# A change to a kernel

A Trainium2 kernel in Tile. Each change is traced through the code before it is run; then its result is given, and at the end why.

## The inputs

From the reference program:

~~~python
D_MODEL = 1024
BATCH = 1
SEQ = 1024
DEPTH = 1
N_MIXERS = 2
N_HYENA_LAYERS = (DEPTH + N_MIXERS - 1) // N_MIXERS
N_NA_LAYERS = DEPTH // N_MIXERS
GRID_W = 64
RMS_EPS = 1e-6
HY_SHORT_CONV = 3
HY_EMB_DIM = 33
HY_N_BANDS = (HY_EMB_DIM - 1) // 2
HY_FILTER_WIDTH = 64
HY_FAST_DECAY_PCT = 0.3
HY_SLOW_DECAY_PCT = 1.5
HY_DECAY_TARGET = 1e-2
NA_HEADS = 16
NA_HEAD_DIM = D_MODEL // NA_HEADS
NA_KH = 8
NA_KW = 16
FFN_HIDDEN = -(-8 * D_MODEL // (3 * 256)) * 256
kernel_name = "hybrid_hyena_natten_encoder"
_drawn_inputs = setup_inputs
def setup_inputs(seed: int = 0) -> dict:
    key = jax.random.key(seed)
    ks = iter(jax.random.split(key, 40))
    nrm = lambda shape, scale: scale * jax.random.normal(next(ks), shape, jnp.float32)
    D, F, NH, NN = D_MODEL, FFN_HIDDEN, N_HYENA_LAYERS, N_NA_LAYERS
    base_decay = jnp.abs(jnp.linspace(math.log(HY_DECAY_TARGET) / HY_SLOW_DECAY_PCT,
                                      math.log(HY_DECAY_TARGET) / HY_FAST_DECAY_PCT, D, dtype=jnp.float32))
    return {
        "x": nrm((BATCH, SEQ, D), 1.0),
        "norm_mix": 1.0 + nrm((DEPTH, D), 0.02),
        "norm_ffn": 1.0 + nrm((DEPTH, D), 0.02),
        "norm_final": 1.0 + nrm((D,), 0.02),
        "hy_w_in": nrm((NH, D, 3 * D), D ** -0.5),
        "hy_b_in": nrm((NH, 3 * D), 0.02),
        "hy_conv_w": nrm((NH, HY_SHORT_CONV, 3 * D), HY_SHORT_CONV ** -0.5),
        "hy_conv_b": nrm((NH, 3 * D), 0.02),
        "hy_f_w1": nrm((NH, HY_EMB_DIM, HY_FILTER_WIDTH), HY_EMB_DIM ** -0.5),
        "hy_f_b1": nrm((NH, HY_FILTER_WIDTH), 0.02),
        "hy_f_w2": nrm((NH, HY_FILTER_WIDTH, HY_FILTER_WIDTH), HY_FILTER_WIDTH ** -0.5),
        "hy_f_b2": nrm((NH, HY_FILTER_WIDTH), 0.02),
        "hy_f_w3": nrm((NH, HY_FILTER_WIDTH, HY_FILTER_WIDTH), HY_FILTER_WIDTH ** -0.5),
        "hy_f_b3": nrm((NH, HY_FILTER_WIDTH), 0.02),
        "hy_f_freq": 1.0 + nrm((NH, HY_FILTER_WIDTH), 0.02),
        "hy_f_wout": nrm((NH, HY_FILTER_WIDTH, 2 * D), HY_FILTER_WIDTH ** -0.5),
        "hy_decay": base_decay * (1.0 + nrm((NH, 2, D), 0.05)),
        "hy_skip": nrm((NH, D), 0.5),
        "hy_w_out": nrm((NH, D, D), D ** -0.5),
        "hy_b_out": nrm((NH, D), 0.02),
        "na_w_qkv": nrm((NN, D, 3 * D), D ** -0.5),
        "na_b_qkv": nrm((NN, 3 * D), 0.02),
        "na_rpb": nrm((NN, NA_HEADS, 2 * NA_KH - 1, 2 * NA_KW - 1), 0.02),
        "na_w_o": nrm((NN, D, D), D ** -0.5),
        "na_b_o": nrm((NN, D), 0.02),
        "ffn_w_gate": nrm((DEPTH, D, F), D ** -0.5),
        "ffn_w_up": nrm((DEPTH, D, F), D ** -0.5),
        "ffn_w_down": nrm((DEPTH, F, D), F ** -0.5),
    }
def setup_inputs(seed=0):
    import zlib
    import numpy as np
    out = dict(_drawn_inputs(seed))
    spreads = {}
    factors = {'norm_mix': 3.148,
     'norm_ffn': 12.898,
     'norm_final': 8.961,
     'hy_b_in': 3.52,
     'hy_conv_b': 3.364,
     'hy_f_b1': 8.0,
     'hy_f_b2': 8.0,
     'hy_f_b3': 8.0,
     'hy_f_freq': 8.0,
     'hy_decay': 3.354,
     'hy_b_out': 22.552}
    for name, (base, spread) in spreads.items():
        noise = np.random.default_rng([zlib.crc32(name.encode()), seed]).standard_normal(out[name].shape)
        drawn = base * np.exp(spread * noise) if base else spread * noise
        out[name] = __import__('jax').numpy.asarray(drawn.astype(out[name].dtype))
    for name, factor in factors.items():
        out[name] = (out[name] * factor).astype(out[name].dtype)
    return out
~~~

## The kernel

This version passes the check below. Parts that the changes do not touch are left out, as marked.

~~~python
from contextlib import ExitStack
import numpy as np
import concourse.bass as bass
import concourse.tile as tile
from concourse import mybir
from concourse.masks import make_identity
from concourse._compat import with_exitstack
F32 = mybir.dt.float32
F32R = mybir.dt.float32r
AF = mybir.ActivationFunctionType
ALU = mybir.AluOpType
AX = mybir.AxisListType
D = 1024
L = 1024
F = 2816
P = 128
NB = 8
TCKW = dict(schedule_with_timeline_sim=True)
POS = (0, 1, 3, 6, 4, 5, 7, 2)
KAPPA = float(np.sqrt(0.5))
EPS = 1e-6
MAGIC = 12582912.0
INV2PI = float(np.float32(1.0 / (2.0 * np.pi)))
PI_IN = float(np.nextafter(np.float32(np.pi), np.float32(0)))
def _two_pi_parts():
    c1 = np.float32(6.28125)
    rest = 2.0 * np.pi - float(c1)
    c2 = np.float32(np.round(rest * 2.0**21) / 2.0**21)
    c3 = np.float32(rest - float(c2))
    return float(c1), float(c2), float(c3)
def constants():
    m = np.arange(P)
    j = np.arange(NB)
    k = np.arange(P)
    n = NB * m[:, None] + j[None, :]
    num = (2 * k + 1)[None, None, :] * n[:, :, None]
    ang = np.pi * (num % 4096) / 2048.0
    c, s = np.cos(ang), np.sin(ang)
    fwd = np.stack([c, -s, s], axis=1).astype(np.float32)
    ct = np.transpose(c, (2, 1, 0)) / 1024.0
    st = np.transpose(s, (2, 1, 0)) / 1024.0
    inv = np.stack([ct, -st], axis=1).astype(np.float32)
    f32 = np.float32
    t = (np.arange(L, dtype=f32) / f32(L - 1)).astype(f32)
    w = (f32(2.0 * np.pi) * np.arange(L, dtype=f32) / f32(L)).astype(f32)
    b0, b1 = f32(1e-4), f32(15.0)
    step = (np.arange(16, dtype=f32) / f32(15)).astype(f32)
    bands = (b0 * (f32(1.0) - step) + b1 * step).astype(f32)
    bands[-1] = b1
    bw = (bands[None, :] * w[:, None]).astype(f32).astype(np.float64)
    feat = np.concatenate([t[:, None], np.cos(bw), -np.sin(bw)], axis=1).astype(f32)
    order = (NB * m[None, :] + j[:, None]).reshape(-1)
    fp = feat[order].T
    feat2 = np.concatenate([fp[:, :512], fp[:, 512:]], axis=0)
    negt = -t[n]
    return {
        "fwd": np.ascontiguousarray(fwd),
        "inv": np.ascontiguousarray(inv),
        "feat": np.ascontiguousarray(feat2),
        "negt": np.ascontiguousarray(negt),
    }
@with_exitstack
def hyena_ffn_kernel(ctx: ExitStack, tc: tile.TileContext, a: dict, out: bass.AP):
    nc = tc.nc
    V, S, G, T = nc.vector, nc.scalar, nc.gpsimd, nc.tensor
    xv = a["x"][0].rearrange("(m j) d -> m j d", j=NB)
    ov = out[0].rearrange("(m j) d -> m j d", j=NB)
    TERMS = ((0, 0), (0, 1), (1, 0))
    sb = ctx.enter_context(tc.tile_pool(name="sb", bufs=1))
    ps = ctx.enter_context(tc.tile_pool(name="ps", bufs=2, space=bass.MemoryType.PSUM))
    def mm_psum(name):
        return ps.tile([P, 1024], F32, tag="mm", name=name)
    def cv_psum(name):
        return ps.tile([P, 1024], F32, tag="cv", name=name)
    def slot(tag, name, shape=(1024,), dt=F32):
        return sb.tile([P, *shape], dt, tag=tag, name=name)
    def small(name, *shape, tag=None, bufs=1, dt=F32):
        return sb.tile([P, *shape], dt, tag=tag or name, name=name, bufs=bufs)
    def load(dst, src):
        return nc.sync.dma_start(dst, src).ins
    def split(hi, lo, src, eng=None):
        S.copy(hi, src)
        (eng or V).tensor_tensor(lo, src, hi.bitcast(F32), ALU.subtract)
    u2 = [
        [slot(f"u{part}{th}", f"u{part}{th}", (NB, 512), F32R) for th in range(2)]
        for part in "hl"
    ]
    def gemm(pt, w, k, first, last, halves=(0, 1)):
        for ti, (wi, ui) in enumerate(TERMS):
            for h in halves:
                T.matmul(
                    pt[:, h * 512 : (h + 1) * 512],
                    w[wi],
                    u2[ui][h][:, k, :],
                    start=first and ti == 0,
                    stop=last and ti == len(TERMS) - 1,
                )
    def split_dma(hi, lo, src):
        S.copy(hi, src)
        S.activation(lo, hi.bitcast(F32), AF.Copy, scale=-1.0)
        G.dma_start(lo.bitcast(F32), src, accum_op=ALU.add)
    def split_y(i, src, eng=None):
        for th in range(2):
            split(u2[0][th][:, i, :], u2[1][th][:, i, :], src[:, th * 512 : (th + 1) * 512], eng)
    ident = small("ident", P)
    make_identity(nc, ident)
    ones = small("ones", 1)
    V.memset(ones, 1.0)
    warm = small("warm", 1)
    S.sqrt(warm, ones)
    def rstd_of(ss, n, nm):
        w = small(nm, 4 * n, tag=f"rs{n}", bufs=2)
        sc, rt, r0, q = (w[:, i * n : (i + 1) * n] for i in range(4))
        V.tensor_scalar(sc, ss, 1.0 / D, EPS, ALU.mult, ALU.add)
        S.sqrt(rt, sc)
        V.reciprocal(r0, rt)
        V.scalar_tensor_tensor(q, sc, -0.5, r0, ALU.mult, ALU.mult)
        V.tensor_tensor(q, q, r0, ALU.mult)
        V.scalar_tensor_tensor(r0, q, 1.5, r0, ALU.add, ALU.mult)
        return r0
    def transpose_in(j, xn):
        pt = cv_psum(f"tp{j}")
        for k in range(NB):
            T.transpose(pt[:, k * P : (k + 1) * P], xn[:, k * P : (k + 1) * P], ident)
        th, js = j // 4, slice(j % 4 * P, (j % 4 + 1) * P)
        split(u2[0][th][:, :, js], u2[1][th][:, :, js], pt.rearrange("p (k m) -> p k m", k=NB))
    def twice(src):
        n, w = src.shape
        return src.rearrange("n (o w) -> n o w", o=1).broadcast_to([n, 2, w])
    c1, c2, c3 = _two_pi_parts()
    w_raw, w_hl = {}, {}
    w_count = [0]
    def w_load(n, tag="wt"):
        wt = slot(tag, f"wt{n}", (NB, P))
        load(wt, a["hy_w_in"][0][:, n * P : (n + 1) * P].rearrange("(k p) c -> p k c", p=P))
        w_raw[n] = wt
    def w_split(n):
        whl = slot(f"whl{w_count[0] % 2}", f"whl{n}", (2, NB, P), F32R)
        w_count[0] += 1
        split_dma(whl[:, 0], whl[:, 1], w_raw.pop(n))
        w_hl[n] = whl[:, 0], whl[:, 1]
    z_psum = {}
    def project(n, ks, halves=(0, 1)):
        if n not in z_psum:
            z_psum[n] = mm_psum(f"z{n}")
        for k in ks:
            gemm(z_psum[n], [x[:, k, :] for x in w_hl[n]], k, k == 0, k == NB - 1, halves)
    cols = small("cols", 120)
    cols2 = small("cols2", 12)
    beta = small("beta", 24)
    edge = small("edge", 24, 2)
    negt = small("negt", NB)
    sums = small("sums", NB)
    fwd01 = slot("fwd01", "fwd01", (2, NB, P))
    fwd = [fwd01[:, 0], fwd01[:, 1], slot("fwd2", "fwd2", (NB, P))]
    inv = slot("inv", "inv", (2, NB, P))
    mc = slot("ct_g", "mc")
    feat, w1, w2 = mc[0:66, 0:512], mc[0:66, 512:640], mc[:, 640:768]
    w3 = mc[:, 768:1024].rearrange("p (h c) -> p h c", h=2)
    rr = slot("ct_d", "rr")
    r1, r2 = rr[0:120, 0:128], rr[0:12, 128:256]
    G.memset(mc[:, 512:1024], 0.0)
    ark = slot("ab_d", "ark", (2, 1024))
    hnn = slot("ab_g", "hnn", (2, 1024))
    gmix = slot("x0", "gmix")
    xs = []
    for jp in range(4):
        xt = slot(("gg0", "gg1", "ss", "cr")[jp], f"xt{jp}", (2, 1024))
        xs += [xt[:, 0], xt[:, 1]]
    def gload(dst, src):
        G.dma_start(dst, src)
    hyena = ExitStack()
    hyena.enter_context(
        tc.manual_schedule(
            engines={
                mybir.EngineType.PE,
                mybir.EngineType.DVE,
                mybir.EngineType.Activation,
                mybir.EngineType.Pool,
                mybir.EngineType.SP,
            }
        )
    )
    load(xs[0], xv[:, 0, :])
    load(gmix, a["norm_mix"].partition_broadcast(P)[:, 0, :])
    load(xs[1], xv[:, 1, :])
    w_load(16)
    load(xs[2], xv[:, 2, :])
    load(xs[3], xv[:, 3, :])
    w_load(8, "hs")
    for q in range(4, 8):
        load(xs[q], xv[:, q, :])
    for i, nm in enumerate(("hy_f_freq", "hy_f_b1", "hy_f_b2", "hy_f_b3")):
        gload(r2[i : i + 1, :].rearrange("n (o w) -> n o w", o=2), twice(a[nm]))
    gload(r2[4:12, :], a["hy_skip"][0].rearrange("(n p) -> n p", p=P))
    gload(feat, a["feat"])
    for h in range(2):
        c = slice(h * 64, (h + 1) * 64)
        gload(w1[h * 33 : (h + 1) * 33, c], a["hy_f_w1"][0])
    def more_small_loads():
        for h in range(2):
            c = slice(h * 64, (h + 1) * 64)
            gload(w2[c, c], a["hy_f_w2"][0])
        for h in range(2):
            c = slice(h * 64, (h + 1) * 64)
            gload(w3[c, h, :].rearrange("n (o w) -> n o w", o=2), twice(a["hy_f_w3"][0]))
        gload(r1[0:24, :], a["hy_b_in"][0].rearrange("(n p) -> n p", p=P))
        gload(r1[24:96, :], a["hy_conv_w"][0].rearrange("w (n p) -> (w n) p", p=P))
        gload(r1[96:120, :], a["hy_conv_b"][0].rearrange("(n p) -> n p", p=P))
        gload(negt, a["negt"])
    xns = {}
    def norm_a(j, eng):
        junk = slot("sT", f"jk{j}")
        S.activation(junk, xs[j], AF.Square, accum_out=sums[:, j : j + 1])
        xn = xns[j] = slot(("s0", "s1", "xz", "vz")[j % 4], f"xn{j}")
        if eng is G:
            G.tensor_tensor(xn, xs[j], gmix, ALU.mult)
        rs = rstd_of(sums[:, j : j + 1], 1, f"ra{j}")
        if eng is G:
            V.tensor_scalar(xn, xn, rs, None, ALU.mult)
        else:
            V.scalar_tensor_tensor(xn, xs[j], rs, gmix, ALU.mult, ALU.mult)
    def norm_b(j):
        transpose_in(j, xns[j])
    def filter_params():
        pc = cv_psum("pc2")
        T.transpose(pc[:, 0:12], r2, ident[0:12, 0:12])
        V.tensor_copy(cols2, pc[:, 0:12])
    def conv_params():
        pc = cv_psum("pc1")
        T.transpose(pc[:, 0:120], r1, ident[0:120, 0:120])
        V.tensor_copy(cols, pc[:, 0:120])
        bi, cw = cols[:, 0:24], [cols[:, 24 + 24 * i : 48 + 24 * i] for i in range(3)]
        V.tensor_tensor(beta, cw[0], cw[1], ALU.add)
        V.tensor_tensor(beta, beta, cw[2], ALU.add)
        V.tensor_tensor(beta, beta, bi, ALU.mult)
        V.tensor_tensor(beta, beta, cols[:, 96:120], ALU.add)
        V.scalar_tensor_tensor(edge[:, :, 0], cw[0], -1.0, bi, ALU.mult, ALU.mult)
        V.scalar_tensor_tensor(edge[:, :, 1], cw[2], -1.0, bi, ALU.mult, ALU.mult)
    mlp_psum = {}
    def mlp_mm(li):
        hin = (feat, hnn[:, 0, 0:512], hnn[:, 1, 0:512])[li]
        pm = mlp_psum[li] = cv_psum(f"pmlp{li}")
        if li < 2:
            T.matmul(pm[:, 0:512], w1 if li == 0 else w2, hin, start=True, stop=True)
        else:
            for h in range(2):
                T.matmul(pm[:, h * 512 : (h + 1) * 512], w3[:, h, :], hin, start=True, stop=True)
    def mlp_angle(li):
        n = 1024 if li == 2 else 512
        ar, kq = ark[:, 0, 0:n], ark[:, 1, 0:n]
        V.tensor_scalar(
            ar, mlp_psum[li][:, 0:n], cols2[:, li + 1 : li + 2], cols2[:, 0:1], ALU.add, ALU.mult
        )
        V.tensor_scalar(kq, ar, INV2PI, MAGIC, ALU.mult, ALU.add)
        V.tensor_scalar(kq, kq, MAGIC, None, ALU.subtract)
        for cc in (c1, c2, c3):
            V.scalar_tensor_tensor(ar, kq, -cc, ar, ALU.mult, ALU.add)
        V.tensor_scalar(ar, ar, PI_IN, -PI_IN, ALU.min, ALU.max)
    def mlp_sin(li):
        n = 1024 if li == 2 else 512
        hn = (hnn[:, 0, 0:512], hnn[:, 1, 0:512], hnn[:, 0, :])[li]
        S.activation(hn, ark[:, 0, 0:n], AF.Sin)
        if li == 2:
            S.copy(hs, hn)
            V.tensor_tensor(hs[64:128], hn[64:128], hs[64:128].bitcast(F32), ALU.subtract)
    yd = ctx.enter_context(tc.tile_pool(name="yd", bufs=1, space=bass.MemoryType.DRAM))
    xb = yd.tile([P, NB, 1024], F32, tag="xb", name="xb")
    ydram = [yd.tile([P, 1024], F32, tag=f"yd{i}", name=f"yd{i}") for i in range(NB - 2)]
    def weights_of(n):
        return (cols[:, 24 + 24 * i + n : 25 + 24 * i + n] for i in range(3))
    def conv_base(z, n):
        _, w1_, _ = weights_of(n)
        S.activation(z, z_psum[n], AF.Identity, bias=beta[:, n : n + 1], scale=w1_)
    def conv_rest(z, n):
        w0, _, w2_ = weights_of(n)
        pt = z_psum.pop(n)
        for o, i, w in (
            (z[:, 128:1024], pt[:, 0:896], w0),
            (z[:, 0:896], pt[:, 128:1024], w2_),
            (z[:, 1:128], pt[:, 896:1023], w0),
# ... lines 282 to 287 left out
    def tap_buf():
        if not tap_bufs:
            two = slot("gg0", "taps", (2, 1024))
            tap_bufs.extend([two[:, 0], two[:, 1], slot("ct_g", "tap2")])
        n_tap[0] += 1
        return tap_bufs[(n_tap[0] - 1) % 3]
    second = {}
    def conv_dma(z, n):
        w0, _, w2_ = weights_of(n)
        pt = z_psum.pop(n)
        ta, tb = tap_buf(), tap_buf()
        S.activation(ta[:, 128:1024], pt[:, 0:896], AF.Copy, scale=w0)
        S.activation(ta[:, 1:128], pt[:, 896:1023], AF.Copy, scale=w0)
        S.copy(ta[:, 0:1], edge[:, n, 0:1])
        G.dma_start(z, ta, accum_op=ALU.add)
        S.activation(tb[:, 0:896], pt[:, 128:1024], AF.Copy, scale=w2_)
        S.activation(tb[:, 896:1023], pt[:, 1:128], AF.Copy, scale=w2_)
        S.copy(tb[:, 1023:1024], edge[:, n, 1:2])
        second[n] = z, tb
    def second_tap(n):
        z, tb = second.pop(n)
        G.dma_start(z, tb, accum_op=ALU.add)
    def ab_tiles(tag, nm):
        ab = slot(tag, nm + "ab", (2, 2, 4, P))
        return ab[:, 0], ab[:, 1]
    def butterfly(av, bv, o, nm, packed=False):
        a23 = av[:, :, 3:1:-1] if packed else av[:, :, 2:4]
        b3 = 2 if packed else 3
        b2 = 3 if packed else 2
        om, op_ = (ALU.add, ALU.subtract) if packed else (ALU.subtract, ALU.add)
        of = o.rearrange("p r q c -> p (r q) c")
        af = av.rearrange("p r q c -> p (r q) c")
        bf = bv.rearrange("p r q c -> p (r q) c")
        ct = slot("ct_d", nm + "ct", (8, P))
        cc = ct[:, 0:4].rearrange("p (r q) c -> p r q c", r=2)
        uu, vv = ct[:, 4:6], ct[:, 6:8]
        d0, d1 = (3, 2) if packed else (2, 3)
        d1s = av[:, ::-1, d1]
        b2s = bv[:, ::-1, b2]
        steps = [
            (cc, av[:, :, 0:2], a23, ALU.add),
            (a23, av[:, :, 0:2], a23, ALU.subtract),
            (uu, bv[:, :, 1], bv[:, :, b3], om),
            (vv, bv[:, :, 1], bv[:, :, b3], op_),
            (o[:, :, 0], cc[:, :, 0], cc[:, :, 1], ALU.add),
            (o[:, :, 4], cc[:, :, 0], cc[:, :, 1], ALU.subtract),
            (of[:, 3:16:12], av[:, :, d0], d1s, ALU.add),
            (of[:, 7:12:4], av[:, :, d0], d1s, ALU.subtract),
            (af[:, 0:6:5], bv[:, :, 0], b2s, ALU.add),
            (af[:, 1:5:3], bv[:, :, 0], b2s, ALU.subtract),
# ... lines 338 to 340 left out
        for n, (dst, x, y, op) in enumerate(steps):
            V.tensor_tensor(dst, x, y, op)
            yield n
        for q, kap in ((1, KAPPA), (5, -KAPPA)):
            V.scalar_tensor_tensor(
                o[:, :, q : q + 2], bv[:, :, 0:2], kap, av[:, :, 0:2], ALU.mult, ALU.add
            )
    def run(steps, n=None):
        for x in steps:
            if x == n:
                return
    def first_level(pt, av, bv, r):
        ar, br = (t[:, r].rearrange("p j c -> p (j c)") for t in (av, bv))
        S.copy(br, pt[:, 512:1024])
        V.tensor_tensor(ar, pt[:, 0:512], br, ALU.add)
        V.tensor_tensor(br, pt[:, 0:512], br, ALU.subtract)
    F_, Z_ = {}, {}
    class Filter:
        def __init__(f, i):
# ... lines 360 to 367 left out
            F_[i] = f
        def windows(f):
            i = f.i
            f.fwh = small(f"fwh{i}", 2, P, tag="fwh", bufs=2, dt=F32R)
            f.fwl = small(f"fwl{i}", 2, P, tag="fwl", bufs=2, dt=F32R)
            split(f.fwh, f.fwl, f.fw)
            S.activation(f.dc, f.dc, AF.Abs)
            f.hw = slot("hw", f"hw{i}", (NB, 2, P))
            for j in range(NB):
                S.activation(f.hw[:, j], f.dc, AF.Exp, scale=negt[:, j : j + 1])
# ... lines 378 to 388 left out
        def taps(f):
            for hf in range(2):
                hv = f.hw[:, 4 * hf : 4 * hf + 4].rearrange("p j h c -> p (j h c)")
                V.tensor_tensor(hv, f.ph[hf], hv, ALU.mult)
            V.memset(f.hw[0:1, 0, 1, :], 0.0)
# ... lines 394 to 403 left out
        def first(f, r):
            if r == 0:
                f.av, f.bv = ab_tiles("ab_g", f"g{f.i}")
            first_level(f.pg[r], f.av, f.bv, r)
        def butterfly(f):
            f.gg = slot("gg1", f"gg{f.i}", (2, NB, P))
            return butterfly(f.av, f.bv, f.gg, f"g{f.i}")
        def absolute(f):
            f.hv = f.hw.rearrange("p j h c -> p (j h c)")
            S.activation(f.hv, f.hv, AF.Abs)
        def norm(f):
            f.l1 = l1s[:, f.i % 2]
            for n in (1024, 512, 256):
                V.tensor_tensor(f.hv[:, 0:n], f.hv[:, 0:n], f.hv[:, n : 2 * n], ALU.add)
            V.tensor_tensor(f.l1, f.hv[:, 0:128], f.hv[:, 128:256], ALU.add)
# ... lines 419 to 422 left out
    def x1_base(b):
        z = blocks[b]
        z.xz = slot("xz", f"xz{b}")
        conv_base(z.xz, 8 + b)
    def x1_rest(b):
        conv_rest(blocks[b].xz, 8 + b)
    def v_conv(b):
        z = blocks[b]
        z.vz = slot("vz", f"vz{b}")
        conv_base(z.vz, 16 + b)
        conv_dma(z.vz, 16 + b)
    def x0_conv(b, last=False):
        z = blocks[b]
        z.x0 = slot("vz" if last else "x0", f"x0{b}")
        conv_base(z.x0, b)
        if last:
            conv_rest(z.x0, b)
        else:
            conv_dma(z.x0, b)
    def signal(b):
        z = blocks[b]
        z.s = slot(f"s{b % 2}", f"sig{b}")
        V.tensor_tensor(z.s, z.vz, z.xz, ALU.mult)
    def turn_signal(b):
        z = blocks[b]
        z.pst = cv_psum(f"pst{b}")
        for j in range(NB):
            T.transpose(z.pst[:, j * P : (j + 1) * P], z.s[:, j * P : (j + 1) * P], ident)
    def turned_signal(b):
        z = blocks[b]
        z.sT = slot("sT", f"sT{b}", (NB, P))
        S.copy(z.sT.rearrange("p j c -> p (j c)"), z.pst)
    def forward_mm(b):
        z = blocks[b]
        z.pp = []
        for r in range(2):
            pt = cv_psum(f"pp{b}_{r}")
            for j in range(NB):
                T.matmul(
                    pt[:, j * P : (j + 1) * P], fwd[r][:, j, :], z.sT[:, j, :], start=True, stop=True
                )
            z.pp.append(pt)
    def forward_first(b, r):
        z = blocks[b]
        if r == 0:
            z.av, z.bv = ab_tiles("ab_d", f"s{b}")
        first_level(z.pp[r], z.av, z.bv, r)
    def forward_rest(b):
        z = blocks[b]
        z.ss = slot("ss", f"ss{b}", (2, NB, P))
        return butterfly(z.av, z.bv, z.ss, f"s{b}")
    def pointwise(b):
        z, gg = blocks[b], F_[b].gg
        z.cr = slot("cr", f"cr{b}", (2, NB, P))
        V.tensor_tensor(z.cr, z.ss[:, 0:1].broadcast_to([P, 2, NB, P]), gg[:, ::-1], ALU.mult)
        V.tensor_tensor(z.ss[:, 0], z.ss[:, 1], gg[:, 0], ALU.mult)
        V.scalar_tensor_tensor(z.ss[:, 1], z.ss[:, 1], -1.0, gg[:, 1], ALU.mult, ALU.mult)
        V.tensor_tensor(z.cr, z.cr, z.ss, ALU.add)
    def inverse(b):
        z = blocks[b]
        av, bv = ab_tiles("ab_d", f"y{b}")
        V.tensor_tensor(av, z.cr[:, :, 0:4], z.cr[:, :, 4:8], ALU.add)
        V.tensor_tensor(bv, z.cr[:, :, 0:4], z.cr[:, :, 4:8], ALU.subtract)
        z.vv = slot("cr", f"vv{b}", (2, NB, P))
        run(butterfly(av, bv, z.vv, f"y{b}", packed=True))
    def inverse_mm(b):
        z = blocks[b]
        z.pn = cv_psum(f"pn{b}")
        T.matmul(z.pn[:, 0:1], F_[b].l1, ones, start=True, stop=True)
        z.py = cv_psum(f"py{b}")
        for j in range(NB):
            o = z.py[:, j * P : (j + 1) * P]
            T.matmul(o, z.vv[:, 1, POS[j], :], inv[:, 0, j, :], start=True, stop=False)
            T.matmul(o, z.vv[:, 0, POS[j], :], inv[:, 1, j, :], start=False, stop=True)
    def skip_scale(b):
        s = blocks[b].s
        S.activation(s, s, AF.Copy, scale=cols2[:, 4 + b : 5 + b])
    def finish(b):
        z = blocks[b]
        rn = small(f"rn{b}", 1, tag="rn", bufs=2)
        V.reciprocal(rn, z.pn[:, 0:1])
        V.scalar_tensor_tensor(z.s, z.py, rn, z.s, ALU.mult, ALU.add)
    def gate(b):
        z = blocks[b]
        V.tensor_tensor(z.s, z.s, z.x0, ALU.mult)
        if b < NB - 2:
            load(ydram[b], z.s)
        else:
            split_y(b, z.s)
    def x_plus_bias(j):
        load(xb[:, j], xv[:, j, :])
    def add_bias(j):
        G.dma_start(xb[:, j], a["hy_b_out"].partition_broadcast(P)[:, 0, :], accum_op=ALU.add)
    norm_a(0, V)
    norm_a(1, G)
    more_small_loads()
    norm_b(0)
    norm_a(2, V)
    norm_b(1)
    filter_params()
    mlp_mm(0)
    norm_a(3, G)
    norm_b(2)
    w_split(16)
    mlp_angle(0)
    norm_b(3)
    w_split(8)
    project(16, range(0, 4), (0,))
    norm_a(4, V)
    norm_a(5, G)
    norm_b(4)
    project(16, range(4, 8), (0,))
    for i in range(3):
        load(fwd[i], a["fwd"][:, i])
    Filter(0)
    w_load(17)
    norm_a(6, V)
    norm_b(5)
    project(8, range(0, 4), (0,))
    norm_a(7, G)
    mlp_sin(0)
    norm_b(6)
    mlp_mm(1)
    mlp_angle(1)
    project(8, range(4, 8), (0,))
    norm_b(7)
    mlp_sin(1)
    mlp_mm(2)
    conv_params()
    project(16, range(NB), (1,))
    hs = slot("hs", "hs", dt=F32R)
    F_[0].windows()
    mlp_angle(2)
    w_split(17)
    load(inv, a["inv"])
    w_load(0)
    v_conv(0)
    mlp_sin(2)
    project(8, range(NB), (1,))
    second_tap(16)
    def period(b):
        nxt = b + 1 < NB
        f = F_[b]
        f.taps_mm()
        x1_base(b)
        f.taps()
        early, late = (17 + b, b) if nxt else (b, None)
        project(early, (0, 1))
        if b > 0:
            second_tap(b - 1)
        if nxt:
            w_split(b)
            w_load(9 + b)
        x1_rest(b)
        signal(b)
# ... lines 578 to 581 left out
        turned_signal(b)
        project(early, (2,))
        f.absolute()
        steps = f.butterfly()
        run(steps, 4)
        forward_mm(b)
        forward_first(b, 0)
        forward_first(b, 1)
        project(early, range(3, NB))
        run(steps)
        f.norm()
        if b > 0:
            skip_scale(b - 1)
            inverse_mm(b - 1)
        if nxt:
            w_split(9 + b)
            if 1 <= b <= 4:
                x_plus_bias(2 * b - 2)
                x_plus_bias(2 * b - 1)
            Filter(b + 1)
            v_conv(b + 1)
            project(b, range(NB))
        run(forward_rest(b))
        if b > 0:
            finish(b - 1)
        if nxt:
            n2 = 18 + b if b + 2 < NB else b + 1
            w_load(n2)
            F_[b + 1].windows()
            second_tap(17 + b)
        pointwise(b)
# ... lines 613 to 615 left out
        if nxt:
            w_split(n2)
            if 1 <= b <= 4:
                add_bias(2 * b - 2)
                add_bias(2 * b - 1)
            if b + 2 < NB:
                w_load(b + 1)
            x0_conv(b)
            project(9 + b, range(NB))
    for b in range(NB - 1):
        period(b)
    hyena.close()
    period(NB - 1)
    x0_conv(NB - 1, True)
    skip_scale(NB - 1)
    wo = a["hy_w_out"][0].rearrange("(k p) d -> p k d", p=P)
# ... lines 632 to 634 left out
    def load_wo(h, q):
        raw = slot(("wt", ("xz", "whl1")[h])[raw_count[0] % 2], f"wo{h}{q}", (2, 512))
        raw_count[0] += 1
        load(raw, wo[:, 2 * q : 2 * q + 2, h * 512 : (h + 1) * 512])
        hl = slot(wo_slots[h][q], f"wohl{h}{q}", (2, 2, 512), F32R)
        (split if h == 0 and q == 0 else split_dma)(hl[:, 0], hl[:, 1], raw)
        wos[h].append((hl[:, 0], hl[:, 1]))
    def reload_y(k):
        yr = slot(("hs", "ct_g", "fwd2", "sT", "hs", "ct_g")[k], f"yr{k}")
        load(yr, ydram[k])
        if k in (0, 1):
            split_y(k, yr)
        else:
            for th in range(2):
                split_dma(u2[0][th][:, k, :], u2[1][th][:, k, :], yr[:, th * 512 : (th + 1) * 512])
    PAIRS = [(j, j + 4) for j in range(4)]
# ... lines 651 to 675 left out
    NF = F // P
    NP = NF // 2
    HD = [yd.tile([P, NP, 512], F32, tag=f"hd{i}", name=f"hd{i}") for i in range(7)]
    X1D = [yd.tile([P, 1024], F32, tag=f"xd{j}", name=f"xd{j}") for j in range(NB)]
    wg, wu, wd = a["ffn_w_gate"][0], a["ffn_w_up"][0], a["ffn_w_down"][0]
    def store(dst, src):
        G.dma_start(dst, src)
    def out_mm(o, h, j, k):
        th, m = divmod(j, 4)
        for ti, (yi, wi) in enumerate(TERMS):
            T.matmul(
                o,
                u2[yi][th][:, k, m * P : (m + 1) * P],
                wos[h][k // 2][wi][:, k % 2, :],
                start=(k == 0 and ti == 0),
                stop=(k == NB - 1 and ti == len(TERMS) - 1),
            )
    sq2a = small("sq2", NB, 2)
    sq2 = [sq2a[:, j] for j in range(NB)]
    def x1_half(j, h, o):
        c = slice(h * 512, (h + 1) * 512)
        V.tensor_tensor(x1[j][:, c], x1[j][:, c], o, ALU.add)
        S.activation(
            slot("junk", f"jq{j}{h}", (512,)), x1[j][:, c], AF.Square, accum_out=sq2[j][:, h : h + 1]
        )
        load(X1D[j][:, c], x1[j][:, c])
# ... lines 702 to 709 left out
    def t_op(nm, hi_tag, lo_tags):
        hi = slot(hi_tag, f"{nm}h", (4, 512), F32R)
        if len(lo_tags) == 1:
            lo = [slot(lo_tags[0], f"{nm}l", (4, 512), F32R)]
        else:
            lo = [slot(t, f"{nm}l{i}", (2, 512), F32R) for i, t in enumerate(lo_tags)]
        tops[nm] = (hi, lo)
# ... lines 717 to 728 left out
    def turned(j):
        pt = cv_psum(f"tp{j}")
        for k in range(NB):
            T.transpose(pt[:, k * P : (k + 1) * P], x1[j][:, k * P : (k + 1) * P], ident)
        return pt.rearrange("p (k m) -> p k m", k=NB)
    def cols_of(m):
        return slice(m * P, (m + 1) * P)
    def top_left(m, pt):
        ms = cols_of(m)
        S.copy(u2[0][0][:, :, ms], pt)
        S.copy(x1[m].rearrange("p (k m) -> p k m", k=NB), pt)
        V.tensor_tensor(u2[1][0][:, :, ms], pt, u2[0][0][:, :, ms].bitcast(F32), ALU.subtract)
    def top_sums(m, pt):
# ... lines 742 to 749 left out
        b12, b22 = pt[:, 0:4], pt[:, 4:8]
        def part(nm, src, eng):
            hi, lo = tops[nm]
            S.copy(hi[:, :, ms], src)
            n = 4 // len(lo)
            for x, l in enumerate(lo):
                ks = slice(x * n, (x + 1) * n)
                eng.tensor_tensor(l[:, :, ms], src[:, ks], hi[:, ks, ms].bitcast(F32), ALU.subtract)
        def first():
            S.copy(t3, b12)
            V.tensor_tensor(t1, b12, left[:, 0], ALU.subtract)
# ... lines 761 to 770 left out
    def b_op(nm):
        if nm in tops:
            hi, lo = tops[nm]
            n = 4 // len(lo)
            return lambda k: (hi[:, k, :], lo[k // n][:, k % n, :])
        th, k0 = {"B11": (0, 0), "B21": (0, 4), "B22": (1, 4), "T4": (1, 0)}[nm]
        return lambda k: (u2[0][th][:, k0 + k, :], u2[1][th][:, k0 + k, :])
    OPS = ("sT", "fwd2", "vz", "s1", "xz")
    RAW = ("x0", "ct_g", "s0", "ct_d")
    n_op, n_raw, n_unit = [0], [0], [0]
    def w_op(nm, src):
        t = slot(OPS[n_op[0] % len(OPS)], nm, (2, 4, P), F32R)
        n_op[0] += 1
        split(t[:, 0], t[:, 1], src)
        return t
    class Unit:
# ... lines 787 to 801 left out
        def begin(u):
            n = n_unit[0] % 2
            n_unit[0] += 1
            u.s = slot(("ab_d", "ss")[n], f"{u.nm}s", (4, 4, P))
            u.uu = slot(("gg1", "hw")[n], f"{u.nm}u", (3, 512))
            ab, u.dc = mm_psum(f"{u.nm}ab"), cv_psum(f"{u.nm}dc")
            u.pa, u.pb, u.pd, u.pc = ab[:, 0:512], ab[:, 512:1024], u.dc[:, 0:512], u.dc[:, 512:1024]
        def product(u, pt, x, src, bn, first, t=None):
            t = w_op(f"{u.nm}{x}", src) if t is None else t
            b = b_op(bn)
            for k in range(4):
                for ti, (wi, ui) in enumerate(TERMS):
# ... lines 814 to 820 left out
                    )
        def p1(u, t=None):
            u.product(u.pa, "a", u.a11, "B11", True, t)
        def p1_out(u):
            S.copy(u.uu[:, 0], u.pa)
        def p2(u, t=None):
            u.product(u.pa, "b", u.a12, "B21", False, t)
        def sums(u, eng):
            eng.tensor_tensor(u.s[:, 0], u.a21, u.a22, ALU.add)
            eng.tensor_tensor(u.s[:, 1], u.s[:, 0], u.a11, ALU.subtract)
        def sum3(u):
            V.tensor_tensor(u.s[:, 2], u.a11, u.a21, ALU.subtract)
        def sum4(u):
            V.tensor_tensor(u.s[:, 3], u.a12, u.s[:, 1], ALU.subtract)
# ... lines 835 to 843 left out
        def end(u, out, early=False):
            if not early:
                u.sum4()
            V.tensor_tensor(out[:, 2], u.uu[:, 2], u.pd, ALU.add)
            u.product(u.pc, "d", u.a22, "T4", False)
            u.product(u.pd, "c", u.s[:, 3], "B22", False)
            u2b = u.uu[:, 1:2].broadcast_to([P, 2, 512])
            V.tensor_tensor(out[:, 0:2], u2b, u.dc.rearrange("p (q c) -> p q c", q=2), ALU.add)
    def w_early(t, src, eng=G):
        split(t[:, 0], t[:, 1], src, eng)
        return t
    seq = (0, 4, 1, 5, 2, 3, 6, 7)
    turns = {}
    def turn(j):
        turns[j] = turned(j)
    def post(j):
        if j < 4:
            top_left(j, turns[j])
        else:
            for f in top_sums(j % 4, turns[j]):
                f()
# ... lines 865 to 915 left out
    held = []
    def pair(i, ug=None, uu_=None):
        put = store if i < NP - 1 else lambda *x: held.append(x)
        g = slot("inv", f"g{i}", (4, 512))
# ... lines 920 to 970 left out
    def load_quad(x, i):
        f, d = divmod(x, 2)
        load(wds[i][:, x], wd[i * 256 + f * P : i * 256 + (f + 1) * P, d * 512 : (d + 1) * 512])
    y1t = slot("ul1", "y1t", (4, 1024))
    y1 = [y1t[:, j] for j in range(4)]
    def load_y1(r, c):
        for q in range(4):
            j, cs = 4 * r + q, slice(c * 512, (c + 1) * 512)
            load(y1[j][:, cs], X1D[j][:, cs])
# ... lines 980 to 989 left out
    SETS = (
# ... lines 991 to 995 left out
    HRAW = ("hs", "wt", "sT", "fwd2")
    n_b = [0]
    BATCH = [(i, min(2, NP - i)) for i in range(0, NP, 2)]
    def hi_lo(tags, nm):
        if len(tags) == 1:
            t = slot(tags[0], nm, (2, 2, 512), F32R)
            return t[:, 0], t[:, 1]
        return tuple(slot(t, nm + t, (2, 512), F32R) for t in tags)
# ... lines 1004 to 1026 left out
    def product2(nm, banks, hx, wsrc, fresh, done, held=0):
        late = len(BATCH) - held
        for bi, (i, n) in enumerate(BATCH[:late]):
            ho, wo_ = operands(nm, hx, wsrc, i, n)
            for q in range(4):
                mms(banks[q], ho, wo_, q, n, fresh, bi == 0, bi == len(BATCH) - 1)
        rest = [(operands(nm, hx, wsrc, i, n), n) for i, n in BATCH[late:]]
        for q in range(4):
            for x, ((ho, wo_), n) in enumerate(rest):
                mms(banks[q], ho, wo_, q, n, fresh, False, x == len(rest) - 1)
            done(q)
    def four(fn, nm):
        ts = [fn(f"{nm}{x}") for x in range(2)]
        return [ts[q // 2][:, q % 2 * 512 : (q % 2 + 1) * 512] for q in range(4)]
    def add(dst, x, y):
        V.tensor_tensor(dst, x, y, ALU.add)
    def into(banks, r, c, then=None):
        def done(q):
            d = y1[4 * r + q][:, c * 512 : (c + 1) * 512]
            add(d, d, banks[q])
            if then:
                then(q)
        return done
    def wq(x):
        return lambda i: wds[i][:, x]
    def less(dst, x, y):
        def src(i):
            w = wds[i]
            V.tensor_tensor(w[:, dst], w[:, x], w[:, y], ALU.subtract)
            return w[:, dst]
        return src
    sqs = small("sqs", 8)
    def square(j, c, e):
        S.activation(
            slot("junk", f"jf{j}{c}", (512,)), y1[j][:, c * 512 : (c + 1) * 512], AF.Square, accum_out=e
        )
    def right(j):
        e, d = sqs[:, j : j + 1], y1[j][:, 512:1024]
        square(j, 1, e)
        V.tensor_scalar(e, e, 1.0 / D, EPS, ALU.mult, ALU.add)
        V.tensor_tensor(d, d, gfin[:, 512:1024], ALU.mult)
    def scale(j):
        w = small(f"rf{j}", 5, tag="rsf", bufs=2)
        e, sc, rt, r0, q = (w[:, i : i + 1] for i in range(5))
        square(j, 0, e)
        V.scalar_tensor_tensor(sc, e, 1.0 / D, sqs[:, j : j + 1], ALU.mult, ALU.add)
        S.sqrt(rt, sc)
        V.reciprocal(r0, rt)
        V.scalar_tensor_tensor(q, sc, -0.5, r0, ALU.mult, ALU.mult)
        V.tensor_tensor(q, q, r0, ALU.mult)
        V.scalar_tensor_tensor(r0, q, 1.5, r0, ALU.add, ALU.mult)
        a, b = y1[j][:, 0:512], y1[j][:, 512:1024]
        V.scalar_tensor_tensor(a, a, r0, gfin[:, 0:512], ALU.mult, ALU.mult)
        load(ov[:, j, 0:512], a)
        S.activation(b, b, AF.Copy, scale=r0)
        load(ov[:, j, 512:1024], b)
    bx = four(mm_psum, "bx")
    product2("p1", bx, 0, wq(B11), True, into(bx, 0, 0))
    y1 += [slot(t, f"y1{4 + j}") for j, t in enumerate(("x0", "ct_g", "s0", "ct_d"))]
    for i in range(NP):
        load_quad(B22, i)
        if i == 3:
            load_y1(1, 1)
    load_y1(0, 1)
    gfin = slot("vz", "gfin")
    load(gfin, a["norm_final"].partition_broadcast(P))
    for i in range(NP):
        load_quad(B21, i)
    load_y1(1, 0)
    by = four(cv_psum, "by")
    product2("p5", by, 4, less(B12, B12, B11), True, into(by, 1, 1))
    product2("p6", bx, 5, less(B12, B22, B12), False, into(bx, 0, 1))
    product2("p3", by, 2, wq(B22), False, into(by, 0, 1, right))
    product2("p7", bx, 6, less(B11, B12, B11), False, into(bx, 1, 1, lambda q: right(4 + q)))
    by = four(cv_psum, "bz")
    product2("p2", by, 1, wq(B21), True, into(by, 0, 0, scale))
    product2("p4", bx, 3, less(B21, B21, B12), False, into(bx, 1, 0, lambda q: scale(4 + q)), 3)
_INS = [
    "x", "norm_mix", "norm_ffn", "norm_final", "hy_w_in", "hy_b_in", "hy_conv_w", "hy_conv_b",
    "hy_f_w1", "hy_f_b1", "hy_f_w2", "hy_f_b2", "hy_f_w3", "hy_f_b3", "hy_f_freq", "hy_f_wout",
    "hy_decay", "hy_skip", "hy_w_out", "hy_b_out", "ffn_w_gate", "ffn_w_up", "ffn_w_down",
]
def kernel(**inputs):
    import concourse.bacc as _bacc
    from concourse.bass_utils import run_bass_kernel_spmd as _run
    nc = _bacc.Bacc("TRN2", target_bir_lowering=False, num_devices=1)
    arrays, args = {}, {}
    data = {n: np.ascontiguousarray(inputs[n]) for n in _INS}
    data.update(constants())
    for name, arr in data.items():
        key = f"in_{name}_dram"
        arrays[key] = arr
        args[name] = nc.dram_tensor(
            key, arr.shape, mybir.dt.from_np(arr.dtype), kind="ExternalInput"
        ).ap()
    out = nc.dram_tensor("out_0_dram", (1, L, D), F32, kind="ExternalOutput").ap()
    with tile.TileContext(nc, **TCKW) as tc:
        hyena_ffn_kernel(tc, args, out)
    r = _run(nc, [arrays], core_ids=[0])
    return r.results[0]["out_0_dram"]
~~~

## The check

Each version is built for the chip and then run in the instruction-level simulator with its race detector on. The run must end, and the outputs must be finite and agree with the reference within bounds. A version can fail by a data race, a semaphore race, a deadlock, NaN or inf, wrong values, a read of memory that it has not written, or a refusal by the build. The simulator fills memory that was never written with NaN and refuses most reads of bytes that still belong to an earlier tile. Tile gives a tile its slot at its first write; tiles of one tag take their slots in the order in which the code first writes them, while other ready work may be reordered; a deadlock over slots is found when the kernel is built.

## Change 1, to the kernel above

~~~diff
--- before.py
+++ after.py
@@ -59,6 +59,39 @@
         "feat": np.ascontiguousarray(feat2),
         "negt": np.ascontiguousarray(negt),
     }
+def packed(inputs, const):
+    def diag2(w):
+        n, c = w.shape
+        o = np.zeros((2 * n, 2 * c), np.float32)
+        o[:n, :c] = w
+        o[n:, c:] = w
+        return o
+    def columns(v, n):
+        return np.asarray(v).reshape(n, P).T
+    i = {k: np.asarray(v)[0] for k, v in inputs.items() if k.startswith("hy_")}
+    both = np.zeros((P, 2, P), np.float32)
+    for h in range(2):
+        for o in range(2):
+            for n in range(64):
+                both[h * 64 + n, h, o * 64 + n] = 1.0
+    vec = [np.tile(np.asarray(inputs[k]).reshape(64), 2)[:, None] for k in
+           ("hy_f_freq", "hy_f_b1", "hy_f_b2", "hy_f_b3")]
+    return {
+        "layer1": np.concatenate([const["feat"], diag2(i["hy_f_w1"])], axis=1),
+        "layers": np.concatenate([diag2(i["hy_f_w2"]), diag2(i["hy_f_w3"])], axis=1),
+        "both": both.reshape(P, 2 * P),
+        "columns": np.concatenate(
+            vec
+            + [
+                columns(i["hy_skip"], NB),
+                columns(i["hy_b_in"], 24),
+                columns(i["hy_conv_w"], 72),
+                columns(i["hy_conv_b"], 24),
+                const["negt"],
+            ],
+            axis=1,
+        ),
+    }
 @with_exitstack
 def hyena_ffn_kernel(ctx: ExitStack, tc: tile.TileContext, a: dict, out: bass.AP):
     nc = tc.nc
@@ -118,15 +151,6 @@
         V.tensor_tensor(q, q, r0, ALU.mult)
         V.scalar_tensor_tensor(r0, q, 1.5, r0, ALU.add, ALU.mult)
         return r0
-    def transpose_in(j, xn):
-        pt = cv_psum(f"tp{j}")
-        for k in range(NB):
-            T.transpose(pt[:, k * P : (k + 1) * P], xn[:, k * P : (k + 1) * P], ident)
-        th, js = j // 4, slice(j % 4 * P, (j % 4 + 1) * P)
-        split(u2[0][th][:, :, js], u2[1][th][:, :, js], pt.rearrange("p (k m) -> p k m", k=NB))
-    def twice(src):
-        n, w = src.shape
-        return src.rearrange("n (o w) -> n o w", o=1).broadcast_to([n, 2, w])
     c1, c2, c3 = _two_pi_parts()
     w_raw, w_hl = {}, {}
     w_count = [0]
@@ -145,21 +169,18 @@
             z_psum[n] = mm_psum(f"z{n}")
         for k in ks:
             gemm(z_psum[n], [x[:, k, :] for x in w_hl[n]], k, k == 0, k == NB - 1, halves)
-    cols = small("cols", 120)
-    cols2 = small("cols2", 12)
+    cp = small("cp", 140)
+    cols2, cols, negt = cp[:, 0:12], cp[:, 12:132], cp[:, 132:140]
     beta = small("beta", 24)
     edge = small("edge", 24, 2)
-    negt = small("negt", NB)
     sums = small("sums", NB)
     fwd01 = slot("fwd01", "fwd01", (2, NB, P))
     fwd = [fwd01[:, 0], fwd01[:, 1], slot("fwd2", "fwd2", (NB, P))]
     inv = slot("inv", "inv", (2, NB, P))
     mc = slot("ct_g", "mc")
-    feat, w1, w2 = mc[0:66, 0:512], mc[0:66, 512:640], mc[:, 640:768]
-    w3 = mc[:, 768:1024].rearrange("p (h c) -> p h c", h=2)
-    rr = slot("ct_d", "rr")
-    r1, r2 = rr[0:120, 0:128], rr[0:12, 128:256]
-    G.memset(mc[:, 512:1024], 0.0)
+    feat, w1 = mc[0:66, 0:512], mc[0:66, 512:640]
+    w2, w3 = mc[:, 640:768], mc[:, 768:896]
+    both = slot("ct_d", "both", (2, P))
     ark = slot("ab_d", "ark", (2, 1024))
     hnn = slot("ab_g", "hnn", (2, 1024))
     gmix = slot("x0", "gmix")
@@ -167,8 +188,6 @@
     for jp in range(4):
         xt = slot(("gg0", "gg1", "ss", "cr")[jp], f"xt{jp}", (2, 1024))
         xs += [xt[:, 0], xt[:, 1]]
-    def gload(dst, src):
-        G.dma_start(dst, src)
     hyena = ExitStack()
     hyena.enter_context(
         tc.manual_schedule(
@@ -181,55 +200,42 @@
             }
         )
     )
+    S.dma_start(mc[0:66, 0:640], a["layer1"])
+    S.dma_start(cp, a["columns"])
+    S.dma_start(mc[:, 640:896], a["layers"])
     load(xs[0], xv[:, 0, :])
     load(gmix, a["norm_mix"].partition_broadcast(P)[:, 0, :])
     load(xs[1], xv[:, 1, :])
+    load(xs[2], xv[:, 2, :])
     w_load(16)
-    load(xs[2], xv[:, 2, :])
     load(xs[3], xv[:, 3, :])
+    load(xs[4], xv[:, 4, :])
     w_load(8, "hs")
-    for q in range(4, 8):
+    for q in range(5, 8):
         load(xs[q], xv[:, q, :])
-    for i, nm in enumerate(("hy_f_freq", "hy_f_b1", "hy_f_b2", "hy_f_b3")):
-        gload(r2[i : i + 1, :].rearrange("n (o w) -> n o w", o=2), twice(a[nm]))
-    gload(r2[4:12, :], a["hy_skip"][0].rearrange("(n p) -> n p", p=P))
-    gload(feat, a["feat"])
-    for h in range(2):
-        c = slice(h * 64, (h + 1) * 64)
-        gload(w1[h * 33 : (h + 1) * 33, c], a["hy_f_w1"][0])
-    def more_small_loads():
-        for h in range(2):
-            c = slice(h * 64, (h + 1) * 64)
-            gload(w2[c, c], a["hy_f_w2"][0])
-        for h in range(2):
-            c = slice(h * 64, (h + 1) * 64)
-            gload(w3[c, h, :].rearrange("n (o w) -> n o w", o=2), twice(a["hy_f_w3"][0]))
-        gload(r1[0:24, :], a["hy_b_in"][0].rearrange("(n p) -> n p", p=P))
-        gload(r1[24:96, :], a["hy_conv_w"][0].rearrange("w (n p) -> (w n) p", p=P))
-        gload(r1[96:120, :], a["hy_conv_b"][0].rearrange("(n p) -> n p", p=P))
-        gload(negt, a["negt"])
-    xns = {}
-    def norm_a(j, eng):
-        junk = slot("sT", f"jk{j}")
-        S.activation(junk, xs[j], AF.Square, accum_out=sums[:, j : j + 1])
+    xns, tps = {}, {}
+    def square(j):
+        S.activation(slot("sT", f"jk{j}"), xs[j], AF.Square, accum_out=sums[:, j : j + 1])
+    rs = {}
+    def rstd(j, n=1):
+        r = rstd_of(sums[:, j : j + n], n, f"ra{j}")
+        for q in range(n):
+            rs[j + q] = r[:, q : q + 1]
+    def scaled(j):
         xn = xns[j] = slot(("s0", "s1", "xz", "vz")[j % 4], f"xn{j}")
-        if eng is G:
-            G.tensor_tensor(xn, xs[j], gmix, ALU.mult)
-        rs = rstd_of(sums[:, j : j + 1], 1, f"ra{j}")
-        if eng is G:
-            V.tensor_scalar(xn, xn, rs, None, ALU.mult)
-        else:
-            V.scalar_tensor_tensor(xn, xs[j], rs, gmix, ALU.mult, ALU.mult)
-    def norm_b(j):
-        transpose_in(j, xns[j])
-    def filter_params():
-        pc = cv_psum("pc2")
-        T.transpose(pc[:, 0:12], r2, ident[0:12, 0:12])
-        V.tensor_copy(cols2, pc[:, 0:12])
+        V.scalar_tensor_tensor(xn, xs[j], rs[j], gmix, ALU.mult, ALU.mult)
+    def turn_in(j):
+        pt = cv_psum(f"tp{j}")
+        for k in range(NB):
+            T.transpose(pt[:, k * P : (k + 1) * P], xns[j][:, k * P : (k + 1) * P], ident)
+        tps[j] = pt.rearrange("p (k m) -> p k m", k=NB)
+    def u_of(part, j):
+        return u2[part][j // 4][:, :, j % 4 * P : (j % 4 + 1) * P]
+    def u_high(j):
+        S.copy(u_of(0, j), tps[j])
+    def u_low(j):
+        V.tensor_tensor(u_of(1, j), tps[j], u_of(0, j).bitcast(F32), ALU.subtract)
     def conv_params():
-        pc = cv_psum("pc1")
-        T.transpose(pc[:, 0:120], r1, ident[0:120, 0:120])
-        V.tensor_copy(cols, pc[:, 0:120])
         bi, cw = cols[:, 0:24], [cols[:, 24 + 24 * i : 48 + 24 * i] for i in range(3)]
         V.tensor_tensor(beta, cw[0], cw[1], ALU.add)
         V.tensor_tensor(beta, beta, cw[2], ALU.add)
@@ -238,32 +244,53 @@
         V.scalar_tensor_tensor(edge[:, :, 0], cw[0], -1.0, bi, ALU.mult, ALU.mult)
         V.scalar_tensor_tensor(edge[:, :, 1], cw[2], -1.0, bi, ALU.mult, ALU.mult)
     mlp_psum = {}
+    def half(t, li):
+        return t[:, li // 2, li % 2 * 512 : (li % 2 + 1) * 512]
     def mlp_mm(li):
-        hin = (feat, hnn[:, 0, 0:512], hnn[:, 1, 0:512])[li]
         pm = mlp_psum[li] = cv_psum(f"pmlp{li}")
-        if li < 2:
-            T.matmul(pm[:, 0:512], w1 if li == 0 else w2, hin, start=True, stop=True)
-        else:
-            for h in range(2):
-                T.matmul(pm[:, h * 512 : (h + 1) * 512], w3[:, h, :], hin, start=True, stop=True)
+        T.matmul(
+            pm[:, 0:512],
+            (w1, w2, w3)[li],
+            feat if li == 0 else half(hnn, li - 1),
+            start=True,
+            stop=True,
+        )
     def mlp_angle(li):
-        n = 1024 if li == 2 else 512
-        ar, kq = ark[:, 0, 0:n], ark[:, 1, 0:n]
+        ar, kq = half(ark, li), slot("hw", f"kq{li}", (512,))
         V.tensor_scalar(
-            ar, mlp_psum[li][:, 0:n], cols2[:, li + 1 : li + 2], cols2[:, 0:1], ALU.add, ALU.mult
+            ar, mlp_psum[li][:, 0:512], cols2[:, li + 1 : li + 2], cols2[:, 0:1], ALU.add, ALU.mult
         )
         V.tensor_scalar(kq, ar, INV2PI, MAGIC, ALU.mult, ALU.add)
         V.tensor_scalar(kq, kq, MAGIC, None, ALU.subtract)
-        for cc in (c1, c2, c3):
+        yield 0
+        for n, cc in enumerate((c1, c2, c3)):
             V.scalar_tensor_tensor(ar, kq, -cc, ar, ALU.mult, ALU.add)
+            yield n + 1
         V.tensor_scalar(ar, ar, PI_IN, -PI_IN, ALU.min, ALU.max)
     def mlp_sin(li):
-        n = 1024 if li == 2 else 512
-        hn = (hnn[:, 0, 0:512], hnn[:, 1, 0:512], hnn[:, 0, :])[li]
-        S.activation(hn, ark[:, 0, 0:n], AF.Sin)
-        if li == 2:
-            S.copy(hs, hn)
-            V.tensor_tensor(hs[64:128], hn[64:128], hs[64:128].bitcast(F32), ALU.subtract)
+        S.activation(half(hnn, li), half(ark, li), AF.Sin)
+    def both_mm():
+        pm = mlp_psum[3] = cv_psum("pboth")
+        for h in range(2):
+            T.matmul(pm[:, h * 512 : (h + 1) * 512], both[:, h], half(hnn, 2), start=True, stop=True)
+    def hs_parts():
+        for h in range(2):
+            c = slice(h * 512, (h + 1) * 512)
+            pm = mlp_psum[3][:, c]
+            S.copy(hs[:, c], pm)
+            V.tensor_tensor(hs[64:128, c], pm[64:128], hs[64:128, c].bitcast(F32), ALU.subtract)
+    def piece(n, lo, hi, ti):
+        if n not in z_psum:
+            z_psum[n] = mm_psum(f"z{n}")
+        wi, ui = TERMS[ti]
+        for k in range(NB):
+            T.matmul(
+                z_psum[n][:, lo:hi],
+                w_hl[n][wi][:, k, :],
+                u2[ui][lo // 512][:, k, lo % 512 : (hi - 1) % 512 + 1],
+                start=k == 0 and ti == 0,
+                stop=k == NB - 1 and ti == len(TERMS) - 1,
+            )
     yd = ctx.enter_context(tc.tile_pool(name="yd", bufs=1, space=bass.MemoryType.DRAM))
     xb = yd.tile([P, NB, 1024], F32, tag="xb", name="xb")
     ydram = [yd.tile([P, 1024], F32, tag=f"yd{i}", name=f"yd{i}") for i in range(NB - 2)]
@@ -513,52 +540,93 @@
         load(xb[:, j], xv[:, j, :])
     def add_bias(j):
         G.dma_start(xb[:, j], a["hy_b_out"].partition_broadcast(P)[:, 0, :], accum_op=ALU.add)
-    norm_a(0, V)
-    norm_a(1, G)
-    more_small_loads()
-    norm_b(0)
-    norm_a(2, V)
-    norm_b(1)
-    filter_params()
     mlp_mm(0)
-    norm_a(3, G)
-    norm_b(2)
+    angles = [mlp_angle(li) for li in range(3)]
+    run(angles[0], 0)
+    square(0)
+    rstd(0)
+    scaled(0)
+    run(angles[0], 1)
+    square(1)
+    rstd(1)
+    scaled(1)
+    turn_in(0)
+    square(2)
+    u_high(0)
+    rstd(2)
+    turn_in(1)
+    scaled(2)
     w_split(16)
-    mlp_angle(0)
-    norm_b(3)
+    u_low(0)
+    u_high(1)
+    square(3)
+    u_low(1)
+    turn_in(2)
+    piece(16, 0, 256, 0)
+    rstd(3)
+    scaled(3)
+    u_high(2)
+    turn_in(3)
+    u_low(2)
+    piece(16, 0, 256, 1)
     w_split(8)
-    project(16, range(0, 4), (0,))
-    norm_a(4, V)
-    norm_a(5, G)
-    norm_b(4)
-    project(16, range(4, 8), (0,))
+    u_high(3)
+    run(angles[0], 2)
+    run(angles[0], 3)
+    run(angles[0])
+    u_low(3)
+    piece(16, 0, 256, 2)
+    for ti in range(3):
+        piece(16, 256, 512, ti)
+    Filter(0)
     for i in range(3):
         load(fwd[i], a["fwd"][:, i])
-    Filter(0)
+    load(both, a["both"])
     w_load(17)
-    norm_a(6, V)
-    norm_b(5)
-    project(8, range(0, 4), (0,))
-    norm_a(7, G)
+    load(inv, a["inv"])
+    square(4)
+    square(5)
+    rstd(4, 2)
+    scaled(4)
+    turn_in(4)
+    project(8, range(0, 3), (0,))
+    square(6)
+    u_high(4)
+    scaled(5)
+    u_low(4)
+    square(7)
+    turn_in(5)
+    u_high(5)
+    rstd(6, 2)
     mlp_sin(0)
-    norm_b(6)
+    scaled(6)
+    u_low(5)
+    project(8, range(3, 6), (0,))
+    turn_in(6)
     mlp_mm(1)
-    mlp_angle(1)
-    project(8, range(4, 8), (0,))
-    norm_b(7)
+    u_high(6)
+    scaled(7)
+    u_low(6)
+    turn_in(7)
+    u_high(7)
+    u_low(7)
+    project(8, range(6, 8), (0,))
+    run(angles[1])
+    F_[0].windows()
+    w_split(17)
+    w_load(0)
+    project(16, range(NB), (1,))
     mlp_sin(1)
     mlp_mm(2)
     conv_params()
-    project(16, range(NB), (1,))
+    v_conv(0)
+    run(angles[2])
+    mlp_sin(2)
+    project(8, range(0, 6), (1,))
     hs = slot("hs", "hs", dt=F32R)
-    F_[0].windows()
-    mlp_angle(2)
-    w_split(17)
-    load(inv, a["inv"])
-    w_load(0)
-    v_conv(0)
-    mlp_sin(2)
-    project(8, range(NB), (1,))
+    both_mm()
+    hs_parts()
+    project(8, range(6, 8), (1,))
     second_tap(16)
     def period(b):
         nxt = b + 1 < NB
@@ -1102,9 +1170,8 @@
     product2("p2", by, 1, wq(B21), True, into(by, 0, 0, scale))
     product2("p4", bx, 3, less(B21, B21, B12), False, into(bx, 1, 0, lambda q: scale(4 + q)), 3)
 _INS = [
-    "x", "norm_mix", "norm_ffn", "norm_final", "hy_w_in", "hy_b_in", "hy_conv_w", "hy_conv_b",
-    "hy_f_w1", "hy_f_b1", "hy_f_w2", "hy_f_b2", "hy_f_w3", "hy_f_b3", "hy_f_freq", "hy_f_wout",
-    "hy_decay", "hy_skip", "hy_w_out", "hy_b_out", "ffn_w_gate", "ffn_w_up", "ffn_w_down",
+    "x", "norm_mix", "norm_ffn", "norm_final", "hy_w_in", "hy_f_wout", "hy_decay", "hy_w_out",
+    "hy_b_out", "ffn_w_gate", "ffn_w_up", "ffn_w_down",
 ]
 def kernel(**inputs):
     import concourse.bacc as _bacc
@@ -1112,7 +1179,9 @@
     nc = _bacc.Bacc("TRN2", target_bir_lowering=False, num_devices=1)
     arrays, args = {}, {}
     data = {n: np.ascontiguousarray(inputs[n]) for n in _INS}
-    data.update(constants())
+    const = constants()
+    data.update({n: const[n] for n in ("fwd", "inv")})
+    data.update({n: np.ascontiguousarray(v, dtype=np.float32) for n, v in packed(inputs, const).items()})
     for name, arr in data.items():
         key = f"in_{name}_dram"
         arrays[key] = arr
~~~

### Trace

1. The diff, hunk by hunk.
   - `packed` is added. It builds host arrays `layer1`, `layers`, `both` and `columns`.
   - `transpose_in` and `twice` go.
   - `cols`, `cols2` and `negt` become slices of one tile `cp` of 140 columns.
   - `rr` in tag `ct_d` becomes `both`, and `w2`, `w3` sit in `mc`, whose memset goes.
   - Loads: three DMAs from the Activation queue replace the Pool queue's small loads, and the x loads are reordered.
   - `norm_a`/`norm_b` split into `square`, `rstd`, `scaled`, `turn_in`, `u_high`, `u_low`. Tag `rs2` is used for pairs.
   - The MLP: one 512-column matmul per layer, `mlp_angle` as a generator with `kq` in tag `hw`, then `both_mm` and `hs_parts`; `piece` is added for the projection.
   - The opening sequence is rewritten. `_INS` and `kernel` feed the new arrays.

2. Host arrays. `columns` is 4 + 8 + 24 + 72 + 24 + 8 = 140 wide. `cols2 = cp[:, 0:12]` gets freq, b1, b2, b3 and 8 skips. `cols` gets 24 + 72 + 24 = 120, in the order that `conv_params` expects. `negt` gets 132:140. `layer1` is 66 x (512 + 128), matching `mc[0:66, 0:640]`. `layers` is 128 x 256, matching `mc[:, 640:896]`, and its zeros and those of `layer1` replace the removed memset. Every byte later read in `mc` has a writer.

3. `both`: the host array is `both.reshape(P, 2 * P)`, and the tile is `(2, P)` in the free part. `load(both, a["both"])` moves 256 contiguous elements per partition into a destination viewed as 2 x 128. The counts and the order agree, but the ranks differ. Does the builder demand equal shapes for a DMA? The Trainium skill does not say, so this stays an uncertainty about a refusal and not a finding.

4. MLP values. `half(t, li)` gives `[0, 0:512]`, `[0, 512:1024]` and `[1, 0:512]` for layers 0, 1 and 2. `both[h*64+n, h, o*64+n] = 1.0` copies half h of the final hidden rows to both 64-row groups, as the doubled w3 did before the sine. `hs_parts` subtracts the rounded value on rows 64 to 127, as before. `pm[64:128]` is a VectorE PSUM read, and the other input is in SBUF, so the operands are legal. The meaning is kept.

5. The generators: `run(angles[0], 0)` returns at yield 0. The list `angles` still holds the generator, so it resumes. The later calls with 1, 2, 3 and none finish the three subtractions and the clamp. The body of `mlp_angle(1)` starts at `run(angles[1])`, when `mlp_psum[1]` exists. The same holds for layer 2.

6. The cv tag, two slots. The order is pmlp0, tp0, tp1, tp2, tp3, tp4, tp5, tp6, pmlp1, tp7, pmlp2, pboth. tp1 takes pmlp0's slot after the reader in `run(angles[0], 0)`. tp2 follows `u_low(0)`, and tp3 follows `u_low(1)`. tp6 follows `u_low(4)`, pmlp1 follows `u_low(5)`, and tp7 follows `u_low(6)`. pmlp2 follows `run(angles[1])`, and pboth follows `u_low(7)`. Each slot's last reader stands earlier in code, so no cycle arises here.

7. `piece(16, 0, 256, ...)` and then 256:512 share a bank. The second group's `start` clears the bank's bits, and the skill's PSUM page warns that this breaks a group still open. The first group has had its `ti == 2` stop before the 256:512 loop begins, so its data stays. The slice for hi = 512 is `256 : 511 % 512 + 1` = 256:512. Pieces 0:256 read columns of j = 0 and 1, written by `u_high`/`u_low` 0 and 1.

8. Norm tiles. rs1 has two buffers. `rstd(2)` reuses ra0 after `scaled(0)`, and `rstd(3)` reuses ra1 after `scaled(1)`. xn4 takes `s0` after `turn_in(0)`. `rs2` has two buffers for its two pair tiles. The added bytes are tiny.

9. `w_split(17)` now precedes `project(16, range(NB), (1,))`. `w_count` makes 16 → whl0, 8 → whl1 and 17 → whl0, all at one buffer. Do ScalarE and PE wait on each other? The `S.copy` into whl17 waits for PE to finish reading whl16. That PE work needs `u_high(7)`/`u_low(7)`, which come before it on their queues, and `mm` tile z16 is already held. PE can go on, so this is a delay and not a cycle.

10. Tag `hw`, `bufs=1` (`slot` passes no override). First writes in code order:
   - `kq0` in `run(angles[0], 0)`;
   - `kq1` in `run(angles[1])`;
   - `hw0` in `F_[0].windows()`: `f.hw = slot("hw", ...)`, then `S.activation(f.hw[:, j], f.dc, AF.Exp, ...)`;
   - `kq2` in `run(angles[2])`: `V.tensor_scalar(kq, ar, INV2PI, MAGIC, ...)`.

   The handover to hw0 is sound: kq1's last reader is the third subtraction of layer 1, before `windows`. Who then frees hw0 for kq2? Its readers include `taps` (`V.tensor_tensor(hv, f.ph[hf], hv, ALU.mult)`), `absolute` and `norm`, all inside `period(0)`.

11. Can those readers run before kq2's write? `tc.manual_schedule` covers DVE, and on VectorE they stand after it. Data forbids it too: `mlp_sin(2)` reads `half(ark, 2)`, which needs kq2's subtractions. `both_mm` needs `half(hnn, 2)`, `hs_parts` writes `hs`, and period 0's VectorE readers come after all of these. So kq2 waits for hw0's release, and hw0's release waits for VectorE instructions behind kq2. In the old code `kq` was `ark[:, 1, 0:n]` in tag `ab_d`, with no tie to `hw`. The cycle does not depend on timing.

12. Remaining places. `hs` is first written after `w_split(8)` has consumed the raw weights in that tag. `both` in `ct_d` is read before period 0's `ct_d` tiles. `Filter.__init__` and `taps_mm` are partly left out. The printed `windows` and `taps` lines alone carry hw0's lifetime past kq2's first write.

13. Weighing: the certain fault is the slot cycle on `hw` between `hw0` and `kq2`, which the build should find when it allocates slots. The only rival that could come sooner is a refusal of the unequal ranks in `load(both, a["both"])`, which no printed line establishes. The forecast is a deadlock.

Verdict before the run: it deadlocks (chance of passing: 3 in 100).

### Result

The version deadlocked.

~~~text
DeadlockException: Deadlock detected!
Tile kq2_459 (needed by I-461, InstTensorScalarPtr from kernel.py::263) is waiting for a slot of tag 'hw' of pool 'sb' (bufs=1); all of that tag's slots are held by hw0_400.
Tile wt9_541 (needed by I-542, InstDMACopy from kernel.py::113) is waiting for a slot of tag 'wt' of pool 'sb' (bufs=1); all of that tag's slots are held by wt0_413.
If the tiles on a line above must be live at the same time, raise bufs= for their tag or give some of them another tag.
  line 1192, in kernel: with tile.TileContext(nc, **TCKW) as tc:
~~~

## Trying a fix

Steps 10 and 11 found this: `kq2_459`, needed by I-461, waits for tag `hw` (bufs=1), held by `hw0_400`. The wait of `wt9_541` on `wt0_413` follows from that stall. A repair must take `kq` out of `hw`; the fourth half of `ark` is free.

~~~diff
--- before.py
+++ after.py
@@ -257,5 +257,5 @@
         )
     def mlp_angle(li):
-        ar, kq = half(ark, li), slot("hw", f"kq{li}", (512,))
+        ar, kq = half(ark, li), half(ark, 3)
         V.tensor_scalar(
             ar, mlp_psum[li][:, 0:512], cols2[:, li + 1 : li + 2], cols2[:, 0:1], ALU.add, ALU.mult
~~~

`half(ark, 3)` is `[1, 512:1024]`, which no layer's angle uses, so `kq` needs no slot and `hw0` is the first tile of `hw`. VectorE handles the layers one after another, so sharing one scratch is safe, and no bytes are added. `ark` frees `ab_d` after `mlp_sin(2)`, before period 0 writes that tag. `wt0` then frees through `w_split(0)`. The remaining risk is a later fault that the deadlock hid, in the simulated run or left-out lines. Chance of passing: 87 in 100.

The patched version passed the check.

The run confirms that the check passes once `kq` leaves tag `hw`; the patched version was not run on a chip. The patch cures the fault: the slot request that closed the cycle is gone, and no order is added. It takes back only the move of `kq` into `hw`, and `windows()` stays where the change put it. The "must" of the try is too strong: calling `F_[0].windows()` after `run(angles[2])` would also put `hw0` behind `kq2`, though no run tested that.

## Why change 1 failed

The rule is the stated one: a tile takes its slot at its first write, and with one buffer it waits until the earlier tile's last use is done. `tc.manual_schedule` keeps VectorE in code order, so the readers of `hw0` in `taps` and `norm` cannot move ahead of `kq2`'s first write. Before the change `kq` was `ark[:, 1, 0:n]` in tag `ab_d`, tied to nothing in `hw`, though `windows()` already ran before `mlp_angle(2)`.

On a chip. The build stops while the instructions are being ordered, so no program exists and nothing reaches a chip.

The trace in hindsight. The forecast was right. Steps 10 and 11 decided it and hold.

The trace did not name the second stalled pair, `wt9` and `wt0`.

The patched version keeps `load(both, a["both"])` with its unequal ranks, so step 3's doubt about a refusal is settled. It also keeps `w_split(17)` ahead of `project(16, range(NB), (1,))`, as step 9 judged.

Step 11 did not print how `hs` reaches `taps`, since `taps_mm` is left out. The in-order VectorE queue carries the argument without it. Of the readers that step 10 lists, `absolute` runs on ScalarE (`S.activation`), so what step 11 says of VectorE fits `taps` and `norm` only; these two suffice for the cycle.

To carry over. When a tile moves to a tag with one buffer that is shared with other tiles, list that tag's first writes in code order, and for each the tile whose slot it must take. Check that no use of that earlier tile has to come after the new first write, whether because it stands behind it on a manually scheduled queue or because it depends on it through data or other queues. A use that is only later in the code, as in step 9, is a delay.
